# A change to a kernel

A Trainium2 kernel in raw Bass. Each change is traced through the code before it is run; then its result is given, and at the end why.

## The inputs

From the reference program:

~~~python
D_MODEL = 1024
BATCH = 1
SEQ = 1024
DEPTH = 1
DEC_BATCH = 1
DEC_SEQ = 64
PAST_LEN = 1024
CHUNK = 64
Q_BLOCK = 128
H_A = 8
DH_A = 64
H_B = 4
DH_B = 64
DV_B = 2 * DH_B
W_A = H_A * DH_A
W_B = H_B * DV_B
D_FF = 2816
CONV_W = 3
EPS = 1e-6
LAYER_IDX = 1
LAMBDA_INIT = 0.8 - 0.6 * math.exp(-0.3 * (LAYER_IDX - 1))
ALIBI_SLOPES = np.array([2.0 ** (-8.0 * (i + 1) / H_B) for i in range(H_B)], dtype=np.float32)
SPLIT_POINTS = [W_A, 2 * W_A, 3 * W_A, 3 * W_A + H_A,
                3 * W_A + H_A + W_B, 3 * W_A + H_A + 2 * W_B, 3 * W_A + H_A + 3 * W_B,
                3 * W_A + H_A + 3 * W_B + D_MODEL]
N_IN = 3 * W_A + H_A + 3 * W_B + 2 * D_MODEL
kernel_name = 'hybrid_fox_diff_convffn_stream_step'
_drawn_inputs = setup_inputs
def setup_inputs(seed: int = 0) -> dict:
    key = jax.random.key(seed)
    keys = jax.random.split(key, 28)
    def n(i, shape, scale):
        return scale * jax.random.normal(keys[i], shape, jnp.float32)
    return {
        'x_prompt': n(0, (BATCH, SEQ, D_MODEL), 1.0),
        'x_sample': n(1, (DEC_BATCH, DEC_SEQ, D_MODEL), 1.0),
        'cache_a_k': n(2, (DEC_BATCH, PAST_LEN, H_A, DH_A), 1.0),
        'cache_a_v': n(3, (DEC_BATCH, PAST_LEN, H_A, DH_A), 1.0),
        'cache_a_logf': jax.nn.log_sigmoid(2.0 + n(4, (DEC_BATCH, PAST_LEN, H_A), 1.0)),
        'cache_b_k': n(5, (DEC_BATCH, PAST_LEN, H_B, 2, DH_B), 1.0),
        'cache_b_v': n(6, (DEC_BATCH, PAST_LEN, H_B, DV_B), 1.0),
        'state_ffn_conv': n(7, (DEC_BATCH, CONV_W - 1, 2 * D_FF), 1.0),
        'g_attn': 1.0 + n(8, (D_MODEL,), 0.1),
        'w_in': n(9, (D_MODEL, N_IN), D_MODEL ** -0.5),
        'b_f': 2.0 + n(10, (H_A,), 0.5),
        'qn_a': 1.0 + n(11, (DH_A,), 0.1),
        'kn_a': 1.0 + n(12, (DH_A,), 0.1),
        'qn_b': 1.0 + n(13, (DH_B,), 0.1),
        'kn_b': 1.0 + n(14, (DH_B,), 0.1),
        'lambda_q1': n(15, (DH_B,), 0.1),
        'lambda_k1': n(16, (DH_B,), 0.1),
        'lambda_q2': n(17, (DH_B,), 0.1),
        'lambda_k2': n(18, (DH_B,), 0.1),
        'subln_b': 1.0 + n(19, (DV_B,), 0.1),
        'w_oa': n(20, (W_A, D_MODEL), W_A ** -0.5),
        'w_ob': n(21, (W_B, D_MODEL), W_B ** -0.5),
        'w_out': n(22, (D_MODEL, D_MODEL), D_MODEL ** -0.5),
        'g_ffn': 1.0 + n(23, (D_MODEL,), 0.1),
        'w_up': n(24, (D_MODEL, 2 * D_FF), D_MODEL ** -0.5),
        'conv_w': n(25, (CONV_W, 2 * D_FF), CONV_W ** -0.5),
        'conv_b': n(26, (2 * D_FF,), 0.01),
        'w_down': n(27, (D_FF, D_MODEL), D_FF ** -0.5),
    }
def setup_inputs(seed=0):
    import zlib
    import numpy as np
    out = dict(_drawn_inputs(seed))
    spreads = {}
    factors = {'cache_a_logf': 4.407, 'qn_a': 3.28, 'lambda_k2': 4.028, 'conv_b': 8.0}
    for name, (base, spread) in spreads.items():
        noise = np.random.default_rng([zlib.crc32(name.encode()), seed]).standard_normal(out[name].shape)
        drawn = base * np.exp(spread * noise) if base else spread * noise
        out[name] = __import__('jax').numpy.asarray(drawn.astype(out[name].dtype))
    for name, factor in factors.items():
        out[name] = (out[name] * factor).astype(out[name].dtype)
    return out
~~~

## The kernel

This version passes the check below. Parts that the changes do not touch are left out, as marked.

~~~python
import math
from contextlib import ExitStack
import concourse.bass as bass
from concourse import mybir
F32 = mybir.dt.float32
F32R = mybir.dt.float32r
F16 = mybir.dt.float16
BF16 = mybir.dt.bfloat16
I32 = mybir.dt.int32
ALU = mybir.AluOpType
ACT = mybir.ActivationFunctionType
AX = mybir.AxisListType.X
P = 128
D = 1024
T_P = 1024
T_S = 64
T = T_P + T_S
PAST = 1024
KB = D // P
# ... lines 20 to 29 left out
EXPONENT = 0x7F800000
ONE_EXP = 1 << 23
# ... lines 32 to 39 left out
GROUPS = [8, 7, 7]
# ... lines 41 to 52 left out
def unit_plan(kind, nxt):
# ... lines 54 to 68 left out
    later = {"VS0": [("VB",)], "CS0": [("VCL",)], **({"V2": [("VA",)], "VT2": [("RD",)], "G02": [("SCALE",)]} if nxt else {})}
    for a, b in WEIGHTS_AFTER[nxt].items():
        then[a] = then.get(a, []) + [("H", b)]
        later[a] = later.get(a, []) + [("L", b)]
# ... lines 73 to 187 left out
def build(nc, ins, outs):
# ... lines 189 to 216 left out
    eps_t = small[:, 0:1]
# ... lines 218 to 238 left out
    ones_b = sb("ones_b", [P, P], BF16)
    peak_b = sb("peak_b", [P, 4], BF16)
    f_scl = sb("f_scl", [P, 32])
# ... lines 242 to 247 stand in the diff
    x_ss, x_rms, x_rs = (w_scl[:, 34 + 9 * i:43 + 9 * i] for i in range(3))
    last_inv = w_scl[:, 32:34]
    peak_w = sb("peak_w", [P, 8], BF16)
    xact = ExitStack()
    banks = [pb(f"bank{i}", [P, 512]) for i in range(2)]
    psS = pb("psS", [P, 3 * 512])
    psT = pb("psT", [P, 2 * 512])
# ... lines 255 to 269 left out
    gain_b = sb1("gain_b", [P, D])
    x_tm = sb1("x_tm", [P, NT, D])
# ... lines 272 to 279 left out
    rows = sb1("rows", [44, 8, P])
# ... lines 281 to 320 left out
    wraw3 = [sb3(f"wraw3_{s}", [P, KB, P]) for s in range(2)]
# ... lines 322 to 340 left out
    sums_out = [psT[:, 0:CHUNKS[0][1]], psT[:, 512:512 + CHUNKS[1][1]], psO[:, 0:CHUNKS[2][1]]]
# ... lines 342 to 345 left out
    sb5, _ = alloc(s5)
    x2s = [sb5(f"x2_{'hl'[h]}", [P, KB, T], F16) for h in range(2)]
    ub = [sb5(f"u{i}", [P, NT * P + 8]) for i in range(2)]
    ct = [sb5(f"ct{i}", [P, TU - 2]) for i in range(2)]
    rstd4 = sb5("rstd4", [P, T])
    sb5("x2_pad", [P, KB * T - T - 2 * (NT * P + 8 + TU - 2)])
    sb5("x1_stays", [P, KB, T])
    gsp = [sb5(f"g_{'hl'[h]}", [P, max(GROUPS) - 1, T], F16) for h in range(2)]
    g_last = [sb5(f"glast_{'hl'[h]}", [P, T], F32R) for h in range(2)]
# ... lines 355 to 361 stand in the diff
    y_tm = [u[:, 0:NT * P].rearrange("p (t c) -> p t c", c=P) for u in ub]
    s5.close()
    s3.close()
    names = ("ld_vec ld_t0 ld_t1 ld_t2 ld_t3 ld_gain xe_a xe_d ld_small ld_clog lf_out c_out x_out "
             "idt cst dst msk vecT vecD xT_f sq_d ms_f sqrt1 xh_s xl_s xh_d pool1 "
             "fz_e fchain lf_d csum_d clT_f clT_e lfT_f lfT_e lam_v lam_a vpad "
             "wraw_s0 wraw_s1 wraw_s2 wraw_s3 wraw_s4 wh_d wl_d pj_f pj_d kcl_d s_f s_d p_d rd_d cb_d t_f th_d tl_d av_f o_d om_d "
# ... lines 369 to 375 stand in the diff
        if isinstance(value, int) and value <= 0:
            return
        e.wait_ge(S[name], value)
    def hold(e, name, value, own):
        if isinstance(value, int) and value <= 0:
            return
        e.wait_ge(S[name], value)
# ... lines 383 to 391 left out
    class Unit:
        def __init__(self, u, kind, nxt):
# ... lines 394 to 396 left out
            self.next_kind = None if not nxt else ("B" if kind == "B" or (isinstance(u, int) and u == 3) else "A")
# ... lines 398 to 410 left out
        def turned_after(self, i, m):
            g = self.grp[i, m]
            before = {n: t for t, n in self.grp.items()}.get(g - 1)
# ... lines 414 to 425 left out
    def _(sp):
# ... lines 427 to 487 left out
        for s in range(2):
            sp.dma_start(wraw3[s][:, 0:4, :], oa[0][s]).then_inc(S[f"w3_s{s}"], 16)
            sp.dma_start(wraw3[s][:, 4:8, :], ob[0][s]).then_inc(S[f"w3_s{s}"], 16)
        with sp.Fori(1, 4) as i:
            for s in range(2):
                sp.wait_ge(S["w3l"], i * 2 + (s - 1))
                sp.dma_start(wraw3[s][:, 0:4, :], oa[i][s]).then_inc(S[f"w3_s{s}"], 16)
                sp.dma_start(wraw3[s][:, 4:8, :], ob[i][s]).then_inc(S[f"w3_s{s}"], 16)
        with sp.Fori(4, 8) as i:
            for s in range(2):
                sp.wait_ge(S["w3l"], i * 2 + (s - 1))
                sp.dma_start(wraw3[s][:], wo[i - 4][s]).then_inc(S[f"w3_s{s}"], 16)
        base, f0 = 8, 0
        up = w_up.rearrange("(k p) (h j c) -> j h p k c", p=P, c=P, h=2)
        dn = w_down.rearrange("(k p) (i s c) -> i s p k c", p=P, c=P, s=2)
        for ng in GROUPS:
            with sp.Fori(0, ng) as i:
                for s in range(2):
                    sp.wait_ge(S["w3l"], i * 2 + (2 * base + s - 1))
                    sp.dma_start(wraw3[s][:], up[i + f0][s]).then_inc(S[f"w3_s{s}"], 16)
            base += ng
            with sp.Fori(0, 4) as i:
                for s in range(2):
                    sp.wait_ge(S["w3l"], i * 2 + (2 * base + s - 1))
                    sp.dma_start(wraw3[s][:, 0:ng, :], dn[i][s][:, f0:f0 + ng, :]).then_inc(S[f"w3_s{s}"], 16)
# ... lines 513 to 515 left out
    def _(pool):
        pool.dma_start(gain_b[:], g_attn.rearrange("(a d) -> a d", a=1).broadcast_to([P, D])).then_inc(S["ld_gain"], 16)
# ... lines 518 to 522 left out
        pool.memset(eps_t, EPS).then_inc(S["cst"], 1)
# ... lines 524 to 627 left out
        for name, value in (("lf_out", 32), ("st_v", 32 * 8), ("st_k", 32 * 8), ("edge_o", 32),
                            ("y_o0", 128), ("y_o1", 128)):
            pool.wait_ge(S[name], value)
    @block.tensor
    def _(pe):
# ... lines 633 to 649 left out
        def transposed(bank, src, tiles, tail_rows=T_S):
# ... lines 651 to 654 left out
        def job(name, n, idx, base_of, U=None, lo=0, hi=None):
            bank = bank_of(idx, U)
# ... lines 657 to 772 left out
        def body(U):
# ... lines 774 to 776 left out
            for it in U.plan:
# ... lines 778 to 810 left out
                elif it[0] == "T":
# ... lines 812 to 822 left out
                    if i == 8:
                        pe.sem_inc(S["hold_pe"], 1)
# ... lines 825 to 872 left out
        def merge(i):
            for s in range(2):
                n3 = i * 2 + s
                pe.wait_ge(S["w3l"], n3 + 1)
                begin = isinstance(i, int) and s == 0
# ... lines 878 to 880 left out
                for c, (c0, m) in enumerate(CHUNKS):
                    j = i * 6 + (3 * s + c)
                    if not isinstance(i, int) or j >= 2:
# ... lines 884 to 891 left out
        with pe.Fori(1, 4) as i:
# ... lines 893 to 900 left out
                           fb == 0 and part == 0, fb == KB - 1 and part == 1)
            r.then_inc(S["ms4_f"], 1)
# ... lines 903 to 908 stand in the diff
                j = 3 * fb + c
                if fb >= 6 and c == 2:
                    pe.wait_ge(S["onb"], 1)
                    spread_peaks(psS[:, fb - 6:fb - 5], fb - 6, fb - 5)
# ... lines 913 to 917 left out
        spread_peaks(psS[:, 2:3], 2, 3)
        blk, f0 = 2 * KB, 0
        for gi, ng in enumerate(GROUPS):
            pe.wait_ge(S["dn_free"], 24 * gi + 3)
            def up(i, h):
                pe.wait_ge(S["w3l"], i * 2 + (blk + h + 1))
                for c, (c0, m) in enumerate(CHUNKS):
                    x = 3 * h + c
                    pe.wait_ge(S["up_free"], i * 6 + (6 * f0 + x + 1))
# ... lines 927 to 933 stand in the diff
                for k in range(KB):
                    pe.wait_ge(S["x2l"], k + 1)
# ... lines 936 to 942 left out
                spread_peaks(psT[:, 0:1], 0, 4)
                up(0, 1)
            with pe.Fori(1 if gi == 0 else 0, ng) as i:
                up(i, 0)
                up(i, 1)
            f0 += ng
            blk += 2 * ng
            final = gi == len(GROUPS) - 1
            tops = psS[:, 1024:1026] if final else psT[:, 0:2]
            pe.wait_ge(S["gl_free"], f0)
            pe.wait_ge(S["up_free"], 6 * f0 + 6)
            def down(i):
                for s in range(2):
                    pe.wait_ge(S["w3l"], i * 2 + (blk + s + 1))
                    for c, (c0, m) in enumerate(CHUNKS):
                        x = 3 * s + c
                        pe.wait_ge(S["dn_free"], i * 6 + (24 * gi + x + 1))
                        split_product(ring_d[c][:, 0:m], w_f[s], gsp, range(ng - 1), slice(c0, c0 + m), 0, 3 * ng - 4)
# ... lines 961 to 967 stand in the diff
                            pe.transpose(psT[0:4 * FB, 512 * x:512 * x + P],
                                         edges[:, 2 * x:2 * x + 2, :].rearrange("p r b -> p (r b)"),
                                         ident[:]).then_inc(S["edgeT_f"], 1)
                    pe.wait_ge(S["gl_free"], f0 + 1)
                    for c, (c0, m) in enumerate(CHUNKS):
                        for x3, (a, b) in enumerate(PASSES):
                            r = mm(ring_d[c][:, 0:m], w_last[s][a][:], g_last[b][:, c0:c0 + m], False, x3 == 2)
                        r.then_inc(S["dn_f"], 1)
                    if final:
                        if s == 0:
                            pe.wait_ge(S["edgeT_e"], 2)
                        for part, out in enumerate((psT[:, 0:512], psT[:, 512:1024], psS[:, 0:512])):
                            x = 3 * s + part
                            pe.wait_ge(S["yT_free"], i * 6 + (x + 1))
                            if part == 0:
                                pe.wait_ge(S["dn_free"], i * 6 + (24 * gi + 3 * s + 6))
                            for j, t in enumerate(TGROUPS[part]):
                                n = T_S if t == 8 else P
                                r = pe.transpose(out[0:n, P * j:P * j + P], y_blk[s][:, P * t:P * t + n], ident[:])
                            r.then_inc(S["yT_f"], 1)
            down(0)
            with pe.Fori(1, 3) as i:
                down(i)
            down(3)
            blk += 8
    @block.scalar
    def _(act):
        def copy(out, in_, **kw):
            return act.activation(out, in_, ACT.Copy, **kw)
# ... lines 997 to 1000 left out
        def w_high(slot, home, batch, sem_name=None, value=None):
            if sem_name:
                act.wait_ge(S[sem_name], value)
            act.wait_ge(S["ws_d"], batch * 4 - 1)
            copy(wsp[slot][0][:], wraw[home], scale=w_scale[:, home:home + 1]).then_inc(S["wh_d"], 1)
        def evacuate(name, n, idx, base_of, U=None):
            bank = bank_of(idx, U)
# ... lines 1008 to 1010 left out
            if kind in ("F", "Q", "K", "V", "G0", "G1"):
                home = PROLOGUE_BLOCKS[kind][2] if U is None else U.home[kind]
                inverse = w_inv[:, home:home + 1]
# ... lines 1014 to 1053 left out
            elif kind in ("VS", "CS"):
                if U is not None:
                    act.wait_ge(S["vb_d" if kind == "CS" else "cb2_d"], U.u + 1)
# ... lines 1057 to 1063 left out
            elif kind in ("G0", "G1"):
# ... lines 1065 to 1067 left out
                if c == 0 and U.nxt:
                    act.wait_ge(S["norm_d"] if g == 1 else S["va_d"], U.u + 2)
                if c == 0 and g == 0 and not U.nxt:
                    act.wait_ge(S["gh2_d"], 1)
                if not U.nxt:
                    inverse = last_inv[:, g:g + 1]
                r = act.activation(gate_st[g][:, tok], src, ACT.Tanh, scale=inverse)
            elif kind == "OT":
                if c == 0:
                    act.wait_ge(S["vcl_d"], U.u + 1)
                    act.wait_ge(S["iv_d"], U.u + 1)
# ... lines 1079 to 1085 left out
        def norm_roots(U=None):
            act.wait_ge(S["ms_i"], 16 if U is None else U.u * 16 + 32)
            act.activation(root[:], meansq[:], ACT.Sqrt, bias=eps_t).then_inc(S["sq_rt"], 1)
        def split_qkv(U=None, parts=(0, 1, 2)):
# ... lines 1090 to 1103 left out
            for part in parts:
                if part == 2:
                    act.wait_ge(S["vb_d"], 1 if U is None else U.u + 2)
                    copy(v_hl[:, 0:8, 0, :], v_tm[:, 0:8, :], scale=v_scale).then_inc(S["sph_d"], 1)
# ... lines 1108 to 1110 left out
        def square(t):
# ... lines 1112 to 1117 left out
            act.activation(sq_t[t % 2][0:n], x_tm[0:n, t, :], ACT.Square, accum_out=x_ss[0:n, t:t + 1]).then_inc(S["sq_d"], 1)
# ... lines 1119 to 1158 left out
        for it in PROLOGUE_PLAN:
# ... lines 1160 to 1166 left out
            elif it[0] == "CLOG":
                act.wait_ge(S["clT_f"], 1)
                copy(clog[:], psT[0:H_A, 0:PAST]).then_inc(S["clT_e"], 1)
# ... lines 1170 to 1173 left out
            elif it[0] == "FORGET":
# ... lines 1175 to 1179 left out
                act.activation(fa[:], fa[:], ACT.Exp, scale=-1.0).then_inc(S["fz_e"], 1)
# ... lines 1181 to 1191 left out
        def body(U):
            u = U.u
            for it in U.plan:
# ... lines 1195 to 1197 left out
                elif it[0] == "VC":
                    act.wait_ge(S["ld_vc"], u * 16 + 16)
                    wait(act, "av_f", U.g0)
                    act.wait_ge(S["cb2_d"], u + 1)
                    copy(vc_hl[:, :, 0, :], vc_raw, scale=c_scale)
                    copy(v_hl[:, 8, 0, :], v_tm[:, 8, :], scale=c_scale).then_inc(S["vch_d"], 1)
                elif it[0] == "E":
                    i, = it[1:]
                    c, n, x = len(KEY_CHUNKS[i]) - 1, keys_of(i), U.turn(i)
                    for m in range(2):
                        low = 6 * x + 3 * m + c
                        act.wait_ge(S["s_d"], U.s0 + U.item[i, c, m])
                        act.activation(sc[x][m][:, 0:n], sc[x][m][:, 0:n], ACT.Exp, bias=smin[:, low:low + 1], scale=-1.0,
                                       accum_out=den[x][:, m:m + 1]).then_inc(S["p_d"], 1)
# ... lines 1212 to 1220 left out
                elif it[0] == "SQO":
# ... lines 1222 to 1224 left out
                    if g == 1:
                        act.wait_ge(S["iv_d"], u + 1)
                    else:
                        act.wait_ge(S["om_d"], g - 1 + (u * 9 - 36))
                    act.activation(junk[:], o_tm[:, i, :], ACT.Square, scale=c_inv if i == 8 else o_inv,
                                   accum_out=sumsq[:, i:i + 1]).then_inc(S["om_d"], 1)
                elif it[0] == "H":
                    name = it[1]
                    before = {"V": U.j0, "K": U.j0 + U.job.get("Q2", 0), "G0": U.j0 + U.job.get("K2", 0),
# ... lines 1234 to 1242 left out
                elif it[0] == "OFIN" and U.kind == "B":
                    act.wait_ge(S["ssq_d"], u - 3)
                    act.activation(rsub, sumsq, ACT.Sqrt, bias=eps_t, scale=1.0 / P).then_inc(S["rs_d"], 1)
# ... lines 1246 to 1255 left out
        def w3_high(s, loaded, sem_name, value):
            act.wait_ge(S[f"w3_s{s}"], loaded)
            wait(act, sem_name, value)
            copy(wsp3[s][0][:], wraw3[s][:]).then_inc(S["w3h"], 1)
# ... lines 1260 to 1271 left out
        def merge(i):
            for s in range(2):
                for c, (c0, m) in enumerate(CHUNKS):
                    j, x = i * 6 + (3 * s + c), (3 * s + c) % 2
                    act.wait_ge(S["mg_d"], j + 1)
                    if isinstance(i, int) and j == 0:
                        act.wait_ge(S["ol_d"], UNITS)
                    copy(ms[0][:, i * 2 + s, c0:c0 + m], mt[x][0][:, 0:m], scale=0.5).then_inc(S["m_h"], 1)
                w3_high(s, (i * 32 + 64) if (isinstance(i, int) and i < 3) or not isinstance(i, int) else 144,
                        "mg_f", i * 6 + (3 * s + 3))
        merge(0)
        with act.Fori(1, 3) as i:
# ... lines 1284 to 1287 left out
        def square4(fb):
            act.wait_ge(S["x1_d"], 3 * fb + 3)
            wait(act, "ms4_f", fb - 1)
            act.activation(sq4[fb % 2][:], x1[:, fb, :], ACT.Square).then_inc(S["sq4_d"], 1)
            act.wait_ge(S["sq4_d"], fb + 1)
# ... lines 1293 to 1298 stand in the diff
        for fb in range(KB):
            if fb < KB - 1:
                square4(fb)
            if fb < 6:
                w3_high(fb % 2, 128 + 16 * (fb // 2 + 2), "wo_f", 3 * fb + 3)
            else:
                act.wait_ge(S["wo_f"], 3 * fb + 3)
                act.wait_ge(S["fs_d"], 3 * (fb - 5))
# ... lines 1307 to 1309 left out
        for k in range(KB):
            copy(x2s[0][:, k, :], x1[:, k, :], scale=x_gain[:, k:k + 1]).then_inc(S["x2h"], 1)
            if k == 1:
                square4(KB - 1)
        act.wait_ge(S["ms4_f"], KB)
        for c, (c0, n) in enumerate(CHUNKS):
# ... lines 1316 to 1327 stand in the diff
                    act.wait_ge(S["state_d"], i * 2 + (2 * f0 + h + 1))
                    act.wait_ge(S["up_free"], i * 6 + (6 * f0 + 3 * h + 9))
                    act.wait_ge(S["gl_free"], i + (f0 + 1))
# ... lines 1331 to 1349 stand in the diff
                else:
# ... lines 1351 to 1359 stand in the diff
            if final:
# ... lines 1361 to 1376 stand in the diff
                            act.wait_ge(S["yT_f"], i * 6 + (3 * s + part + 1))
                            bank = (psT[:, 0:512], psT[:, 512:1024], psS[:, 0:512])[part]
                            whole = 3 if part < 2 else 2
                            r = copy(y_tm[s][:, 3 * part:3 * part + whole, :],
                                     bank[:, 0:whole * P].rearrange("p (t c) -> p t c", c=P))
# ... lines 1382 to 1396 stand in the diff
        chain = [0]
        def link(ins, name="fchain"):
# ... lines 1399 to 1405 left out
        def scaled_rest(out, in_, scale, high):
            return dve.scalar_tensor_tensor(out, in_, scale, high, ALU.mult, ALU.subtract)
        dve.memset(one_t, 1.0)
        dve.memset(ones_b[:], 1.0).then_inc(S["onb"], 1)
        def w_low(slot, home, number):
            dve.wait_ge(S["wh_d"], number)
            scaled_rest(wsp[slot][1][:], wraw[home], w_scale[:, home:home + 1], wsp[slot][0][:]).then_inc(S["wl_d"], 1)
        def w_peak(home, loaded):
            dve.wait_ge(S[f"wraw_s{home}"], loaded * 16)
            dve.tensor_reduce(out=peak_w[:, home:home + 1], in_=wraw[home].rearrange("p k c -> p (k c)"), axis=AX,
                              op=ALU.max, apply_absolute_value=True).then_inc(S["wa_d"], 1)
        def power_of(top, scale, inverse, found, steps, before, headroom):
            dve.tensor_scalar(top, found, 2.0 ** -100, None, ALU.max).then_inc(S[steps], 1)
            dve.wait_ge(S[steps], before + 1)
            dve.tensor_scalar(top.bitcast(I32), top.bitcast(I32), EXPONENT, None, ALU.bitwise_and).then_inc(S[steps], 1)
            dve.wait_ge(S[steps], before + 2)
            dve.tensor_scalar(inverse.bitcast(I32), top.bitcast(I32), float(-headroom * ONE_EXP), None, ALU.add)
            dve.tensor_scalar(scale.bitcast(I32), top.bitcast(I32), -1.0, float((254 + headroom) * ONE_EXP),
                              ALU.mult, ALU.add).then_inc(S[steps], 1)
            dve.wait_ge(S[steps], before + 3)
        def w_power(number, found, batch, more):
            lo, hi = batch
            dve.wait_ge(S["wp_f"], number)
            power_of(w_top[:, lo:hi], w_scale[:, lo:hi], w_inv[:, lo:hi], found[:, 0:hi - lo], "ws_d", number * 4 - 4, 14)
            dve.tensor_tensor(w_inv[:, lo:hi], w_inv[:, lo:hi], more, ALU.mult).then_inc(S["ws_d"], 1)
# ... lines 1431 to 1486 left out
        dve.tensor_reduce(out=lamt[:, 128:130], in_=lamt[:, 0:128].rearrange("p (a d) -> p a d", a=2),
                          axis=AX, op=ALU.add).then_inc(S["lam_v"], 1)
# ... lines 1489 to 1506 left out
        def scale_of(found, scale, inverse, n0, p_inverse):
            top = scl[:, 1:2]
            for n, step in enumerate((
# ... lines 1510 to 1513 left out
                step().then_inc(S["scd"], 1)
                dve.wait_ge(S["scd"], n0 + n + 1)
            dve.tensor_scalar(scale.bitcast(I32), top.bitcast(I32), -1.0, float(268 * ONE_EXP), ALU.mult, ALU.add)
            return dve.tensor_scalar(inverse, inverse, p_inverse, None, ALU.mult).then_inc(S[found], 1)
        def peak_of_v(U=None):
            dve.wait_ge(S["pj_d"], J1["V2"] if U is None else U.j0 + U.job["V2"])
            dve.tensor_reduce(out=v_peak, in_=zv[:, 0:T_P], axis=AX, op=ALU.max,
                              apply_absolute_value=True).then_inc(S["va_d"], 1)
# ... lines 1522 to 1525 left out
        def cached_k_low(n, bank, c):
            dve.wait_ge(S["pj_d"], n)
            rest(kcs[1][:, 512 * c:512 * c + 512], bank[:], kcs[0][:, 512 * c:512 * c + 512]).then_inc(S["kcl_d"], 1)
# ... lines 1529 to 1585 left out
        def body(U):
# ... lines 1587 to 1589 left out
            for it in U.plan:
# ... lines 1591 to 1596 left out
                    dve.tensor_copy(o_inv, v_inv).then_inc(S["iv_d"], 1)
# ... lines 1598 to 1605 left out
                elif it[0] == "CA":
                    dve.wait_ge(S["ld_vc"], u * 16 + 16)
                    dve.tensor_reduce(out=scl[:, 4:5], in_=vc_raw.rearrange("p t c -> p (t c)"), axis=AX, op=ALU.max,
                                      apply_absolute_value=True)
                    dve.tensor_reduce(out=scl[:, 5:6], in_=v_tm[:, 8, :], axis=AX, op=ALU.max,
                                      apply_absolute_value=True).then_inc(S["cm_d"], 1)
                    dve.wait_ge(S["cm_d"], u + 1)
                    dve.tensor_tensor(c_peak, scl[:, 4:5], scl[:, 5:6], ALU.max).then_inc(S["ca_d"], 1)
# ... lines 1614 to 1629 left out
                elif it[0] == "S":
# ... lines 1631 to 1633 left out
                    for m in range(2):
# ... lines 1635 to 1647 left out
                        dve.tensor_tensor_reduce(out=sc[x][m][:, k0:k0 + n], in0=psS[:, b:b + n], in1=term, scale=1.0,
                                                 scalar=smin[:, low - 1:low] if c else 3e38, op0=ALU.add, op1=ALU.min,
                                                 accum_out=smin[:, low:low + 1]).then_inc(S["s_d"], 1)
                elif it[0] == "C":
# ... lines 1652 to 1663 left out
                    dve.scalar_tensor_tensor(sc[x][0][:, 0:n], sc[x][1][:, 0:n], rd[:, 0:1], sc[x][0][:, 0:n],
                                             ALU.mult, ALU.add).then_inc(S["cb_d"], 1)
# ... lines 1666 to 1675 left out
                elif it[0] == "AV":
# ... lines 1677 to 1683 left out
                    dve.tensor_reduce(out=o_tm[rows_o, i, w * m:w * m + w],
                                      in_=psO[rows_o, 0:2 * w].rearrange("p (a d) -> p d a", a=2),
                                      axis=AX, op=ALU.add).then_inc(S["o_d"], 1)
# ... lines 1687 to 1704 left out
                elif it[0] == "OFIN":
# ... lines 1706 to 1710 left out
                    dve.tensor_tensor(sumsq, sumsq, inv0[:], ALU.mult).then_inc(S["ssq_d"], 1)
# ... lines 1712 to 1729 left out
        def w3_low(s, number):
            dve.wait_ge(S["w3h"], number)
            rest(wsp3[s][1][:], wraw3[s][:], wsp3[s][0][:]).then_inc(S["w3l"], 1)
# ... lines 1733 to 1738 left out
        def merge(i):
            for s in range(2):
                for c, (c0, m) in enumerate(CHUNKS):
# ... lines 1742 to 1750 left out
                    dve.tensor_tensor(mt[x][0][:, 0:m], mt[x][0][:, 0:m], mt[x][1][:, 0:m], ALU.add).then_inc(S["mg_d"], 1)
# ... lines 1752 to 1756 left out
        with dve.Fori(0, 4) as i:
# ... lines 1758 to 1761 left out
        def peak(s, loaded):
            dve.wait_ge(S[f"w3_s{s}"], loaded)
            dve.tensor_reduce(out=peak_b[:, s:s + 1], in_=wraw3[s][:].rearrange("p k c -> p (k c)"), axis=AX,
                              op=ALU.max, apply_absolute_value=True).then_inc(S["fp_d"], 1)
        def power_scale(found, before, top, scale, inverse, bank, done):
            dve.wait_ge(S["fp_f"], found)
            dve.tensor_scalar(top, bank, 2.0 ** -100, None, ALU.max).then_inc(S[done], 1)
            dve.wait_ge(S[done], before + 1)
            dve.tensor_scalar(top.bitcast(I32), top.bitcast(I32), EXPONENT, None, ALU.bitwise_and).then_inc(S[done], 1)
            dve.wait_ge(S[done], before + 2)
            dve.tensor_scalar(inverse.bitcast(I32), top.bitcast(I32), float(-14 * ONE_EXP), None, ALU.add)
            dve.tensor_scalar(scale.bitcast(I32), top.bitcast(I32), -1.0, float(268 * ONE_EXP), ALU.mult, ALU.add
                              ).then_inc(S[done], 1)
        def up_scale(s, found, steps, bank):
            power_scale(found, steps, f_top[:, s:s + 1], f_scale[:, s:s + 1], f_next[:, s:s + 1], bank[:, s:s + 1], "fs_d")
        def up_low(s):
            scaled_rest(w_f[s][1], wraw3[s][:], f_scale[:, s:s + 1], w_f[s][0]).then_inc(S["w3l"], 1)
# ... lines 1779 to 1792 stand in the diff
                        ).then_inc(S["w3l"], 1)
        for fb in range(KB):
            if fb >= 6:
                peak(fb - 6, 128 + 16 * 5)
            for c, (c0, m) in enumerate(CHUNKS):
# ... lines 1798 to 1801 left out
                dve.tensor_tensor(x1[:, fb, c0:c0 + m], banks[j % 2][:, 0:m], x_in[fb % 2][:, c0:c0 + m],
                                  ALU.add).then_inc(S["x1_d"], 1)
                dve.wait_ge(S["x1_d"], j + 1)
                r = dve.tensor_reduce(out=x_peaks[:, j:j + 1], in_=x1[:, fb, c0:c0 + m], axis=AX, op=ALU.max,
                                      apply_absolute_value=True)
            if fb >= 6:
                up_scale(fb - 6, fb - 5, 3 * (fb - 6), psS)
# ... lines 1809 to 1812 left out
            else:
                if fb == KB - 1:
# ... lines 1815 to 1820 left out
                    dve.tensor_reduce(out=peak_b[:, 2:3], in_=x_peaks[:], axis=AX, op=ALU.max,
                                      apply_absolute_value=True).then_inc(S["fp_d"], 1)
# ... lines 1823 to 1825 left out
                    take_inverse(6)
# ... lines 1827 to 1830 left out
        dve.wait_ge(S["x1_d"], 3 * KB)
        for k in range(KB):
            dve.wait_ge(S["x2h"], k + 1)
# ... lines 1834 to 1840 stand in the diff
            dve.memset(ub[h][:, 0:2], 0.0).then_inc(S["pads"], 1)
            dve.memset(ct[h][:, 0:2], 0.0).then_inc(S["pads"], 1)
        dve.sem_inc(S["u_free"], 2)
        dve.sem_inc(S["gl_free"], 1)
        blk, f0 = 2 * KB, 0
        for gi, ng in enumerate(GROUPS):
            def pair_of(i, follows, later):
                pp = blk // 2 - KB
                dve.wait_ge(S["fi_d"], i + (pp + 1))
                for h in range(2):
                    dve.wait_ge(S["u_free"], i * 2 + (2 * f0 + h + 1))
                    inv = f_inv[:, h:h + 1]
                    for c, (c0, m) in enumerate(CHUNKS):
# ... lines 1854 to 1859 left out
                        else:
                            dve.scalar_tensor_tensor(ub[h][:, c0 + 2:T_P + 2], src[:, 0:T_P - c0], inv, rstd4[:, c0:T_P],
                                                     ALU.mult, ALU.mult)
                            r = dve.scalar_tensor_tensor(ub[h][:, T_P + 4:TU], src[:, T_P - c0:m], inv, rstd4[:, T_P:T],
# ... lines 1864 to 1875 stand in the diff
                                             ALU.mult, ALU.add).then_inc(S["c1_d"], 1)
                    gap = TU - 2 - T_P
                    dve.tensor_copy(edges[:, :, b].rearrange("p (a r) -> p a r", r=2),
# ... lines 1879 to 1881 left out
                    dve.scalar_tensor_tensor(ct[h][:], ub[h][:, 0:TU - 2], taps[0][:, bass.ds(b, 1)], ct[h][:],
                                             ALU.mult, ALU.add).then_inc(S["u_free"], 1)
                    if h == 0:
                        dve.wait_ge(S["w3h"], i * 2 + (blk + 3))
                        if follows == "up":
                            up_low(0)
                        else:
                            down_low(0, ng)
                if follows == "up":
                    dve.wait_ge(S["w3h"], i * 2 + (blk + 4))
# ... lines 1892 to 1895 left out
                if follows == "up":
                    steps = 4 * (f0 - gi)
                    dve.wait_ge(S["gm_d"], i + (f0 + 1))
                    dve.tensor_reduce(out=g_found, in_=ct[1][:], axis=AX, op=ALU.max, apply_absolute_value=True
                                      ).then_inc(S["gx_d"], 1)
                    dve.wait_ge(S["gx_d"], i * 4 + (steps + 1))
                    power_of(g_top, g_scale, g_inv[:, bass.ds(i, 1)], g_found, "gx_d", i * 4 + (steps + 1), 14)
# ... lines 1903 to 1912 stand in the diff
                    scaled_rest(gsp[1][:, i, T_P:T], ct[1][:, T_P + 2:TU - 2], g_scale, gsp[0][:, i, T_P:T]
                                ).then_inc(S["gl_free"], 1)
# ... lines 1915 to 1921 stand in the diff
                pair_of(i, "up", "up")
            pair_of(ng - 2, "up", "down")
            pair_of(ng - 1, "down", "down")
            f0 += ng
            blk += 2 * ng
            final = gi == len(GROUPS) - 1
            tops = psS[:, 1024:1026] if final else psT[:, 0:2]
            def down(i, follows, later):
                pp = blk // 2 - KB
                dve.wait_ge(S["fi_d"], i + (pp + 1))
                for s in range(2):
                    for c, (c0, m) in enumerate(CHUNKS):
                        x = 3 * s + c
                        dve.wait_ge(S["dn_f"], i * 6 + (24 * gi + x + 1))
                        now = x1[:, i * 2 + s, c0:c0 + m]
                        out = y_blk[s][:, c0:c0 + m] if final else now
# ... lines 1938 to 1961 stand in the diff
            down(3, None if final else "up", None if final else "up")
            blk += 8
# ... lines 1964 to 1968 left out
_OUTS = [(1, T_P, D), (1, T_S, D),
# ... lines 1970 to 1987 left out
~~~

## The check

Each version is built for the chip and then run in the instruction-level simulator with its race detector on. The run must end, and the outputs must be finite and agree with the reference within bounds. A version can fail by a data race, a semaphore race, a deadlock, NaN or inf, wrong values, a read of memory that it has not written, or a refusal by the build. The simulator fills memory that was never written with NaN and refuses most reads of bytes that still belong to an earlier tile.

## Change 1, to the kernel above

~~~diff
--- before.py
+++ after.py
@@ -242,6 +242,7 @@
     f_top, f_scale, f_next, f_inv = (f_scl[:, 2 * i:2 * i + 2] for i in range(4))
     x_top, x_scale, x_inv = (f_scl[:, 8 + i:9 + i] for i in range(3))
     x_gain = f_scl[:, 16:24]
+    w_sum = f_scl[:, 24:26]
     x_peaks = sb("x_peaks", [P, 3 * KB])
     w_scl = sb("w_scl", [P, 64])
     w_top, w_scale, w_inv, w_more = (w_scl[:, 6 * i:6 * i + 6] for i in range(4))
@@ -355,7 +356,8 @@
     w_last = [[sb5(f"wlast_{'hl'[h]}{i}", [P, P], F32R) for h in range(2)] for i in range(2)]
     g_scl = sb5("g_scl", [P, 16])
     g_found, g_top, g_scale, g_inv = g_scl[:, 0:1], g_scl[:, 1:2], g_scl[:, 2:3], g_scl[:, 8:16]
-    sb5("g_stays", [P, (2 * max(GROUPS) * T - (max(GROUPS) - 1) * T - 2 * T - 4 * P - 16)])
+    squares = sb5("squares", [P, D], BF16)
+    sb5("g_stays", [P, (2 * max(GROUPS) * T - (max(GROUPS) - 1) * T - 2 * T - 4 * P - 16 - 512)])
     edges = sb5("edges", [P, 4, 2 * FB])
     edge_rows = sb5("edge_rows", [4 * FB, 2, P])
     y_blk = [c[:, 0:T] for c in ct]
@@ -369,7 +371,7 @@
              "rs_d of_d sq_rt rt_d norm_d sph_d spl_d vch_d vcl_d dch st_v st_k st_g0 st_g1 ld_vc ld_kc ld_cum "
              "w3_s0 w3_s1 w3h w3l oh_d ol_d mg_f mg_d ld_g gmul m_h m_l ld_xi0 ld_xi1 wo_f x1_d sq4_d sq4h sq4l "
              "ms4_f sqrt4 x2h x2l on4 ones_d up_f up_free u_free edge_d edge_o edgeT_f edgeT_e ct_a c1_d silu_d gm_d gh_d gl_free dn_f dn_free "
-             "hold_pe cm_d ssq_d va_d vb_d ca_d cb2_d scd iv_d gx_d rw_d "
+             "hold_pe cm_d ssq_d va_d vb_d ca_d cb2_d scd iv_d gx_d rw_d wq_d "
              "wa_d wp_f ws_d gs_d gh2_d fp_d fp_f fs_d fi_d xp_d xs_d onb dst_a dst_m idr ms_o ms_i rt_o rt_i state_d yT_f yT_free y_o0 y_o1 pads hold_dve hold_pool dchain").split()
     S = {n: sem(n) for n in names}
     def wait(e, name, value):
@@ -903,6 +905,9 @@
         def spread_peaks(out, n, number):
             pe.wait_ge(S["fp_d"], number)
             mm(out, ones_b[:], peak_b[:, n:n + 1], True, True).then_inc(S["fp_f"], 1)
+        def spread_next(out, n, number, read):
+            pe.wait_ge(S["fs_d"], read)
+            spread_peaks(out[:, n:n + 1], n, number)
         for fb in range(KB):
             pe.wait_ge(S["w3l"], KB + fb + 1)
             for c, (c0, m) in enumerate(CHUNKS):
@@ -927,7 +932,7 @@
                     split_product(ring_u[x][:, 0:m], w_f[h], x2s, range(KB), slice(c0, c0 + m)
                                   ).then_inc(S["up_f"], 1)
                     if c == 2:
-                        spread_peaks(psT[:, h:h + 1], h, i * 2 + (blk - 2 * KB + h + 4))
+                        spread_next(psT, h, i * 2 + (blk - 2 * KB + h + 4), i * 10 + (5 * (blk - 2 * KB + h + 4) - 18))
             if gi == 0:
                 pe.wait_ge(S["w3l"], blk + 1)
                 pe.wait_ge(S["up_free"], 6)
@@ -961,7 +966,7 @@
                         mm(ring_d[c][:, 0:m], w_f[s][PASSES[2][0]][:, ng - 2, :], gsp[PASSES[2][1]][:, ng - 2, c0:c0 + m],
                            False, False)
                         if c == 1 and not (final and isinstance(i, int) and i == 3):
-                            spread_peaks(tops[:, s:s + 1], s, i * 2 + (blk - 2 * KB + s + 4))
+                            spread_next(tops, s, i * 2 + (blk - 2 * KB + s + 4), i * 10 + (5 * (blk - 2 * KB + s + 4) - 18))
                     if final and isinstance(i, int) and i == 0 and s == 0:
                         pe.wait_ge(S["edge_d"], 2 * FB)
                         for x in range(2):
@@ -1293,6 +1298,14 @@
             copy(sq4s[fb % 2][0][:], sq4[fb % 2][:]).then_inc(S["sq4h"], 1)
         def up_high(s):
             copy(w_f[s][0], wraw3[s][:], scale=f_scale[:, s:s + 1]).then_inc(S["w3h"], 1)
+        def square_sum(s, loaded, number, rows, name=None, value=None):
+            act.wait_ge(S[f"w3_s{s}"], loaded)
+            if name:
+                act.wait_ge(S[name], value)
+            act.activation(squares[:, 0:rows * P], wraw3[s][:, 0:rows, :].rearrange("p k c -> p (k c)"), ACT.Square,
+                           accum_out=w_sum[:, s:s + 1]).then_inc(S["wq_d"], 1)
+            act.wait_ge(S["wq_d"], number - 3)
+            copy(peak_b[:, s:s + 1], w_sum[:, s:s + 1]).then_inc(S["fp_d"], 1)
         def down_high(s, ng):
             copy(w_f[s][0][:, 0:ng - 1, :], wraw3[s][:, 0:ng - 1, :], scale=f_scale[:, s:s + 1])
             copy(w_last[s][0][:], wraw3[s][:, ng - 1, :], scale=f_scale[:, s:s + 1]).then_inc(S["w3h"], 1)
@@ -1316,12 +1329,17 @@
             act.activation(rstd4[:, c0:c0 + n], sums_out[c], ACT.Sqrt, bias=eps_t).then_inc(S["sqrt4"], 1)
         act.sem_inc(S["yT_free"], 3)
         act.wait_ge(S["pads"], 4)
+        act.activation(f_scl[:, 27:28], eps_t, ACT.Silu)
+        square_sum(0, 64 + 16 * 10, 4, KB)
         pair, f0 = 8, 0
         state = cstate.rearrange("p (r b) -> p b r", r=2)
         for gi, ng in enumerate(GROUPS):
             if gi:
                 act.wait_ge(S["dn_f"], 24 * gi)
-            def pair_of(i, more):
+            def pair_of(i, follows, later):
+                pp = pair - KB
+                if follows == "up":
+                    square_sum(1, i * 16 + (64 + 16 * (pp + 10)), i * 2 + (2 * pp + 5), KB)
                 for h in range(2):
                     act.wait_ge(S["u_free"], i * 2 + (2 * f0 + h + 1))
                     copy(ub[h][:, T_P + 2:T_P + 4], state[:, i + (f0 + FB * h), :]).then_inc(S["state_d"], 1)
@@ -1331,19 +1349,19 @@
                     b = i + (f0 + FB * h)
                     act.activation(ct[h][:], ub[h][:, 2:TU], ACT.Identity, scale=taps[2][:, bass.ds(b, 1)],
                                    bias=cbias[:, bass.ds(b, 1)]).then_inc(S["ct_a"], 1)
-                    if h == 1 and not more:
+                    if h == 0 and follows == "down":
+                        square_sum(1, 64 + 16 * (i + pp + 10), i * 2 + (2 * pp + 5), ng - 1, "rw_d", 8 * gi + 2)
+                    if h == 1 and follows != "up":
                         act.wait_ge(S["u_free"], i * 2 + (2 * f0 + 3))
                         act.activation(ct[0][:], ct[0][:], ACT.Silu).then_inc(S["silu_d"], 1)
-                    act.wait_ge(S[f"w3_s{h}"], i * 16 + (64 + 16 * (pair + 2)))
-                    act.wait_ge(S["fs_d"], i * 6 + (6 * pair + 3 * h + 9 - 48))
-                    if more:
+                    act.wait_ge(S["fs_d"], i * 10 + (10 * pp + 5 * h + 11))
+                    if follows == "up":
                         up_high(h)
                     else:
                         down_high(h, ng)
-                if more:
+                if follows == "up":
                     act.wait_ge(S["u_free"], i * 2 + (2 * f0 + 3))
                     act.activation(ct[0][:], ct[0][:], ACT.Silu).then_inc(S["silu_d"], 1)
-                if more:
                     act.wait_ge(S["gx_d"], i * 4 + (4 * (f0 - gi) + 4))
                     copy(gsp[0][:, i, 0:T_P], ct[1][:, 0:T_P], scale=g_scale)
                     copy(gsp[0][:, i, T_P:T], ct[1][:, T_P + 2:TU - 2], scale=g_scale).then_inc(S["gh_d"], 1)
@@ -1351,9 +1369,15 @@
                     act.wait_ge(S["gm_d"], i + (f0 + 1))
                     copy(g_last[0][:, 0:T_P], ct[1][:, 0:T_P])
                     copy(g_last[0][:, T_P:T], ct[1][:, T_P + 2:TU - 2]).then_inc(S["gh_d"], 1)
-            with act.Fori(0, ng - 1) as i:
-                pair_of(i, True)
-            pair_of(ng - 1, False)
+                if later == "up":
+                    square_sum(0, i * 16 + (64 + 16 * (pp + 11)), i * 2 + (2 * pp + 6), KB)
+                else:
+                    square_sum(0, 64 + 16 * (i + pp + 11), i * 2 + (2 * pp + 6), ng - 1, "rw_d",
+                               8 * gi + (1 if follows == "up" else 3))
+            with act.Fori(0, ng - 2) as i:
+                pair_of(i, "up", "up")
+            pair_of(ng - 2, "up", "down")
+            pair_of(ng - 1, "down", "down")
             pair += ng
             f0 += ng
             final = gi == len(GROUPS) - 1
@@ -1361,16 +1385,20 @@
                 for x in range(2):
                     act.wait_ge(S["edgeT_f"], x + 1)
                     copy(edge_rows[:, x, :], psT[0:4 * FB, 512 * x:512 * x + P]).then_inc(S["edgeT_e"], 1)
-            def down(i):
+            def down(i, follows, later):
+                pp = pair - KB
                 for s in range(2):
-                    if not (final and isinstance(i, int) and i == 3):
-                        act.wait_ge(S[f"w3_s{s}"], i * 16 + (64 + 16 * (pair + 2)))
+                    if follows:
                         act.wait_ge(S["dn_f"], i * 6 + (24 * gi + 3 * s + 3))
-                        act.wait_ge(S["fs_d"], i * 6 + (6 * pair + 3 * s + 9 - 48))
-                        if isinstance(i, int) and i == 3:
+                        act.wait_ge(S["fs_d"], i * 10 + (10 * pp + 5 * s + 11))
+                        if follows == "up":
                             up_high(s)
                         else:
                             down_high(s, ng)
+                    if s == 0 and follows == "up":
+                        square_sum(1, i * 16 + (64 + 16 * (pp + 10)), i * 2 + (2 * pp + 5), KB)
+                    elif s == 0 and follows:
+                        square_sum(1, i * 16 + (64 + 16 * (pp + 10)), i * 2 + (2 * pp + 5), ng - 1, "rw_d", i * 2 + (8 * gi + 4))
                     if final:
                         wait(act, f"y_o{s}", i * 32)
                         for part in range(3):
@@ -1382,15 +1410,18 @@
                             if part == 2:
                                 r = copy(y_tm[s][0:T_S, 8, :], bank[0:T_S, 2 * P:3 * P])
                             r.then_inc(S["yT_free"], 1)
+                if later == "up":
+                    square_sum(0, i * 16 + (64 + 16 * (pp + 11)), i * 2 + (2 * pp + 6), KB)
+                elif later == "down":
+                    square_sum(0, i * 16 + (64 + 16 * (pp + 11)), i * 2 + (2 * pp + 6), ng - 1, "rw_d", i * 2 + (8 * gi + 5))
             if final:
-                down(0)
-                with act.Fori(1, 3) as i:
-                    down(i)
-                down(3)
+                down(0, "down", "down")
+                down(1, "down", "down")
             else:
-                with act.Fori(0, 3) as i:
-                    down(i)
-                down(3)
+                with act.Fori(0, 2) as i:
+                    down(i, "down", "down")
+            down(2, "down", None if final else "up")
+            down(3, None if final else "up", None if final else "up")
             pair += 4
     @block.vector
     def _(dve):
@@ -1779,14 +1810,25 @@
         def take_inverse(steps, kind="up"):
             dve.wait_ge(S["fs_d"], steps)
             dve.tensor_scalar(f_inv, f_next, x_inv if kind == "up" else 1.0, None, ALU.mult).then_inc(S["fi_d"], 1)
-        def down_peak(s, loaded, ng, number):
+        def root_scale(s, found, before, bank):
+            top, scale, inverse = f_top[:, s:s + 1], f_scale[:, s:s + 1], f_next[:, s:s + 1]
+            dve.wait_ge(S["fp_f"], found)
+            dve.tensor_scalar(top, bank[:, s:s + 1], 2.0 ** -100, None, ALU.max).then_inc(S["fs_d"], 1)
+            dve.wait_ge(S["fs_d"], before + 1)
+            dve.tensor_scalar(top.bitcast(I32), top.bitcast(I32), EXPONENT, None, ALU.bitwise_and).then_inc(S["fs_d"], 1)
+            dve.wait_ge(S["fs_d"], before + 2)
+            dve.tensor_scalar(top.bitcast(I32), top.bitcast(I32), -0.5, float(204 * ONE_EXP), ALU.mult, ALU.add
+                              ).then_inc(S["fs_d"], 1)
+            dve.wait_ge(S["fs_d"], before + 3)
+            dve.tensor_scalar(scale.bitcast(I32), top.bitcast(I32), EXPONENT, None, ALU.bitwise_and).then_inc(S["fs_d"], 1)
+            dve.wait_ge(S["fs_d"], before + 4)
+            dve.tensor_scalar(inverse.bitcast(I32), scale.bitcast(I32), -1.0, float(254 * ONE_EXP), ALU.mult, ALU.add
+                              ).then_inc(S["fs_d"], 1)
+        def scale_rows(s, loaded, ng):
             dve.wait_ge(S[f"w3_s{s}"], loaded)
             rows = wraw3[s][:, 0:ng - 1, :]
             dve.tensor_tensor(rows, rows, g_inv[:, 0:ng - 1].rearrange("p (k a) -> p k a", a=1).broadcast_to([P, ng - 1, P]),
                               ALU.mult).then_inc(S["rw_d"], 1)
-            dve.wait_ge(S["rw_d"], number)
-            dve.tensor_reduce(out=peak_b[:, s:s + 1], in_=rows.rearrange("p k c -> p (k c)"), axis=AX,
-                              op=ALU.max, apply_absolute_value=True).then_inc(S["fp_d"], 1)
         def down_low(s, ng):
             scaled_rest(w_f[s][1][:, 0:ng - 1, :], wraw3[s][:, 0:ng - 1, :], f_scale[:, s:s + 1], w_f[s][0][:, 0:ng - 1, :])
             scaled_rest(w_last[s][1][:], wraw3[s][:, ng - 1, :], f_scale[:, s:s + 1], high_of(w_last[s][0][:])
@@ -1834,7 +1876,6 @@
             scaled_rest(x2s[1][:, k, :], x1[:, k, :], x_gain[:, k:k + 1], x2s[0][:, k, :]).then_inc(S["x2l"], 1)
             if k == 3:
                 square_low(KB - 1)
-        peak(0, 64 + 16 * 10)
         dve.wait_ge(S["sqrt4"], 3)
         link(dve.reciprocal(rstd4[:], rstd4[:]))
         for h in range(2):
@@ -1864,12 +1905,9 @@
                                                          ALU.mult, ALU.mult)
                         r.then_inc(S["up_free"], 1)
                         if c == 2:
-                            up_scale(h, i * 2 + (2 * pp + h + 4), i * 6 + (6 * pp + 3 * h + 6), psT)
-                    if h == 0:
-                        if follows == "up":
-                            peak(1, i * 16 + (64 + 16 * (pp + 10)))
-                        else:
-                            down_peak(1, 64 + 16 * (i + pp + 10), ng, 8 * gi + 2)
+                            root_scale(h, i * 2 + (2 * pp + h + 4), i * 10 + (10 * pp + 5 * h + 6), psT)
+                    if h == 0 and follows == "down":
+                        scale_rows(1, 64 + 16 * (i + pp + 10), ng)
                     b = i + (f0 + FB * h)
                     dve.wait_ge(S["ct_a"], i * 2 + (2 * f0 + h + 1))
                     dve.scalar_tensor_tensor(ct[h][:], ub[h][:, 1:TU - 1], taps[1][:, bass.ds(b, 1)], ct[h][:],
@@ -1903,10 +1941,8 @@
                 else:
                     dve.wait_ge(S["w3h"], i * 2 + (blk + 4))
                     down_low(1, ng)
-                if later == "up":
-                    peak(0, i * 16 + (64 + 16 * (pp + 11)))
-                else:
-                    down_peak(0, 64 + 16 * (i + pp + 11), ng, 8 * gi + (1 if follows == "up" else 3))
+                if later == "down":
+                    scale_rows(0, 64 + 16 * (i + pp + 11), ng)
                 dve.wait_ge(S["gh_d"], i + (f0 + 1))
                 if follows == "up":
                     scaled_rest(gsp[1][:, i, 0:T_P], ct[1][:, 0:T_P], g_scale, gsp[0][:, i, 0:T_P])
@@ -1915,7 +1951,7 @@
                 else:
                     rest(g_last[1][:, 0:T_P], ct[1][:, 0:T_P], g_last[0][:, 0:T_P])
                     rest(g_last[1][:, T_P:T], ct[1][:, T_P + 2:TU - 2], g_last[0][:, T_P:T]).then_inc(S["gl_free"], 1)
-                take_inverse(i * 6 + (6 * pp + 12), follows)
+                take_inverse(i * 10 + (10 * pp + 16), follows)
             if gi == 0:
                 pair_of(0, "up", "up")
             with dve.Fori(1 if gi == 0 else 0, ng - 2) as i:
@@ -1938,24 +1974,20 @@
                         dve.scalar_tensor_tensor(out, ring_d[x % 3][:, 0:m], f_inv[:, s:s + 1], now, ALU.mult, ALU.add
                                                  ).then_inc(S["dn_free"], 1)
                         if follows and c == 0:
-                            up_scale(s, i * 2 + (2 * pp + s + 4), i * 6 + (6 * pp + 3 * s + 6), tops)
+                            root_scale(s, i * 2 + (2 * pp + s + 4), i * 10 + (10 * pp + 5 * s + 6), tops)
                     if follows:
                         dve.wait_ge(S["w3h"], i * 2 + (blk + 3 + s))
                         if follows == "up":
                             up_low(s)
                         else:
                             down_low(s, ng)
-                        if s == 0 and follows == "up":
-                            peak(1, i * 16 + (64 + 16 * (pp + 10)))
-                        elif s == 0:
-                            down_peak(1, i * 16 + (64 + 16 * (pp + 10)), ng, i * 2 + (8 * gi + 4))
+                        if s == 0 and follows == "down":
+                            scale_rows(1, i * 16 + (64 + 16 * (pp + 10)), ng)
                 if follows:
                     dve.wait_ge(S["dn_free"], i * 6 + (24 * gi + 9))
-                    take_inverse(i * 6 + (6 * pp + 12), follows)
-                if later == "up":
-                    peak(0, i * 16 + (64 + 16 * (pp + 11)))
-                elif later == "down":
-                    down_peak(0, i * 16 + (64 + 16 * (pp + 11)), ng, i * 2 + (8 * gi + 5))
+                    take_inverse(i * 10 + (10 * pp + 16), follows)
+                if later == "down":
+                    scale_rows(0, i * 16 + (64 + 16 * (pp + 11)), ng)
             with dve.Fori(0, 2) as i:
                 down(i, "down", "down")
             down(2, "down", None if final else "up")
~~~

### Trace

**Step 1. The hunks.**
- `w_sum = f_scl[:, 24:26]`: two new columns of `f_scl`.
- `squares`: BF16 [P, 1024] in s5, with `g_stays` shortened by 512 words.
- `wq_d`: a new semaphore.
- PE: `spread_next` adds a wait on `fs_d` before a spread, in `up` and `down` (psT, or psS 1024:1026).
- ACT: `square_sum` writes `squares`, `w_sum`, `peak_b` and increments `wq_d`, `fp_d`. A dummy Silu writes `f_scl[:, 27:28]`.
- ACT `pair_of`/`down`: new arguments, new `fs_d` counts, the `w3_s` waits moved into `square_sum`.
- DVE: `root_scale` (five `fs_d` steps) replaces `up_scale` in the loops. `scale_rows` is `down_peak` without the reduction. The `peak` calls for blocks from number 4 on go.

**Step 2. Space and names.** 1024 bf16 values are 2048 bytes, or 512 fp32 words, so `edges` keeps its offset. `squares` starts 9T + 528 words into a 16T region. `f_scl` has 32 columns and the printed slices stop at 24. Columns 24, 25 and 27 collide with nothing printed. The printed name list is 156 long with `wq_d`. The earlier tensor under `squares` is in left-out lines; the first write does follow `wo_f` 24 and `ms4_f` 8, so the output projection's and the norm's matmuls are done.

**Step 3. Is the new arithmetic right?** `ones_b` sums `peak_b` over partitions, giving the block's sum of squares. With exponent field E, the mask leaves E·2^23. Then −0.5 and 204·2^23 give (408−E)·2^22, which is exact in fp32. For E from 27 up it is at most 381·2^22, below 2^31. Masking gives field S = floor(204 − E/2). For `w_up`, the sum is about 131072/1024 = 128, E = 134, S = 137, scale 2^10. Since |w| is below 2^((e+1)/2), the scaled weight is below about 2^14 and fits fp16. The inverse field 254 − S is exactly 1/scale. Weights near 32 leave a residual near 2^-6, which the low half still resolves. The bf16 rounding of the sum moves the bound by under one percent. For down, the sum covers rows 0..ng−2, the rows `scale_rows` multiplied; row ng−1 goes to F32R `w_last`. Values hold.

**Step 4. `fs_d` counts.** The prologue leaves 6 (`up_scale` twice). `root_scale` number N=4+2pp+h has `before` = 10pp+5h+6: 6 for N=4, 11 for N=5, 16 for N=6. ACT waits `10 * pp + 5 * h + 11`: 11, 16, 21. `take_inverse` waits 16 after the first pair. At `down(0)` of group 0, pp=8: before 86, ACT 91, inverse 96. All match, because `pair` and `blk` step by ng and 4 pairs alike.

**Step 5. Can PE write psT's bank while DVE reads the neighbour column?** Columns 0 and 1 share a bank, and `fp_d` now comes from ACT, so DVE order no longer protects it. `spread_next` waits 5N−18. For N=5 that is 7, the first increment of `root_scale` 4, whose `before` is 6. For N=6, with i=1, 10+20−18 = 12 = 11+1. Only the first instruction of `root_scale` reads PSUM, and it carries that increment. In `down`, s=0 at pp=8 has N=20 and waits 82 = 81+1. The one unguarded spread, N=4, needs `fp_d` 4, issued by ACT after its Sqrt reads of `sums_out`. The Trainium skill's PSUM page raises an error for two engines in one bank × quadrant; these waits keep them apart.

**Step 6. Can `fp_d` 4 from ACT arrive before 3 from DVE?** ACT's `pads` wait of 4 precedes `square_sum`. The `pads` memsets follow every DVE `fp_d` increment on a strict FIFO. Ordered.

**Step 7. Hazards inside `square_sum`.** `wq_d` ≥ number−3: N=4 waits 1, N=5 waits 2. The copy reads `w_sum` after the accumulation landed, which covers the same-engine read after write. From N=6 on, `peak_b[:, s]` for N was last read by PE for N−2. ACT has waited for that scale: for N=6, `fs_d` 11 and 16 were passed. For N=4 and N=5 the prologue `fs_d` waits 3 and 6 cover it. The same chain covers rewriting `w_sum`, and the previous `wq_d` wait covers `squares`. Output bf16, accumulator fp32, SBUF operands: legal on ACT.

**Step 8. The moved load waits.** `w3_s0` reaches 128 after merge, 192 after `wo`, 208 for up block 0, 224 for block 1. `square_sum(0, 224)` matches block 1, whose load needs `w3l` 17, that is block 0's first low half. `square_sum(1)` in pair 0 also waits 224; that load needs `w3l` 18, also from the prologue. In pair i the tail waits for block i+2, loaded after `w3l` 2i+19, which is `up_low(0)` of this pair, already fed by ACT's `up_high(0)`. `up_high` needs no load wait of its own, since the same block's `square_sum` ran earlier on ACT. DVE's low halves follow `w3h`. A new load waits on `w3l`, after both readers.

**Step 9. `rw_d`.** DVE order in a group: pair ng−2 tail gives 1, pair ng−1 gives 2 then 3, `down(0)` 4, 5, `down(1)` 6, 7, `down(2)` 8. ACT waits 1; 2, 3; `i * 2 + 4` and `i * 2 + 5` for i=0,1; then 8. Eight per group agrees with `8 * gi`. Final `down(2)` has no later call on either engine, and `down(3)` neither; PE skips the spread at i == 3.

**Step 10. Cycles?** Pair ng−1: ACT issues Identity h=0, then waits `rw_d` 2. DVE does `scale_rows(1)` before it waits `ct_a`, so it does not need ACT there. In the tail, DVE's `scale_rows(0)` precedes its `gh_d` wait, and ACT gives `gh_d` before waiting `rw_d`. In `down` s=1, PE's spread needs ACT's `square_sum(1)`, which needs `dn_f` of s=0 (already issued), `root_scale` of s=0, and `scale_rows(1)` after `down_low(0)`. None depends on PE's s=1 work. In the final group, ACT's tail sum follows its y copies, whose transposes PE issues before entering the next i. No cycle closes.

**Step 11. `f_scale` and `f_next` reuse.** `root_scale` for the next block of slot s runs after DVE's low half of the same slot, itself after `w3h`. `f_next` is rewritten only after the `fi_d` wait. Both orders stand.

**Step 12. Weighing.** No fault was met. The riskiest new access is PE's spread into psT beside DVE's read in the same bank, closed by `pe.wait_ge(S["fs_d"], read)`. The residual doubt is what lies under `squares` in unseen lines. The forecast is that the check passes.

Verdict before the run: it passes the check (chance of passing: 88 in 100).

### Result

The version passed the check. It also gave the right result on a Trainium2 chip.

## Why change 1 passed

A near version failed with a data race:

~~~text
PsumBankConflict: PSUM bank conflict (core 0): PE WRITE(psT) and the earlier DVE READ(psT) both use PSUM bank 5, partitions 0-31, and nothing orders them: the earlier instruction is DVE instruction #1607 and engine PE is only synchronized with DVE instructions through #1602.
[cut]
~~~

From that version to this one:

~~~diff
--- before.py
+++ after.py
@@ -906,4 +906,7 @@
             pe.wait_ge(S["fp_d"], number)
             mm(out, ones_b[:], peak_b[:, n:n + 1], True, True).then_inc(S["fp_f"], 1)
+        def spread_next(out, n, number, read):
+            pe.wait_ge(S["fs_d"], read)
+            spread_peaks(out[:, n:n + 1], n, number)
         for fb in range(KB):
             pe.wait_ge(S["w3l"], KB + fb + 1)
@@ -930,5 +933,5 @@
                                   ).then_inc(S["up_f"], 1)
                     if c == 2:
-                        spread_peaks(psT[:, h:h + 1], h, i * 2 + (blk - 2 * KB + h + 4))
+                        spread_next(psT, h, i * 2 + (blk - 2 * KB + h + 4), i * 10 + (5 * (blk - 2 * KB + h + 4) - 18))
             if gi == 0:
                 pe.wait_ge(S["w3l"], blk + 1)
@@ -964,5 +967,5 @@
                            False, False)
                         if c == 1 and not (final and isinstance(i, int) and i == 3):
-                            spread_peaks(tops[:, s:s + 1], s, i * 2 + (blk - 2 * KB + s + 4))
+                            spread_next(tops, s, i * 2 + (blk - 2 * KB + s + 4), i * 10 + (5 * (blk - 2 * KB + s + 4) - 18))
                     if final and isinstance(i, int) and i == 0 and s == 0:
                         pe.wait_ge(S["edge_d"], 2 * FB)
~~~

The easiest place to break is the spread matmul that PE writes into `psT[:, h:h + 1]` while DVE may still read the neighbour column in the same bank. `psS` takes three 2 KiB banks after the two of `banks`, so `psT` begins in bank 5, the bank that the message names.

Before change 1, DVE itself incremented `fp_d` in `peak` or `down_peak`, after the previous scale's steps, whose `fs_d` waits show that its PSUM read had completed. PE's `fp_d` wait therefore also covered that read. Now ACT increments `fp_d` in `square_sum`. In a pair with `follows == "up"`, `square_sum(1, ...)` comes before ACT waits for that pair's first `root_scale`, so PE's `fp_d` wait no longer covers DVE's read of column 0.

`pe.wait_ge(S["fs_d"], read)` restores the order. With `read` = 5N−18, spread 5 waits 7: `root_scale` 4 starts from `before` 6, and its first instruction is the only one that reads PSUM. Spread 20 waits 82, that is 81 + 1.

The near version differs only in lacking this wait at the two call sites. Its message reports PE's write to psT against an earlier DVE read, with PE synchronized through #1602 and the read at #1607. The read is likely `root_scale`'s `ALU.max` of the bank. The rule, that two engines in one bank × quadrant must be ordered, comes from the PSUM page and the message.

The trace in hindsight. The forecast was right. Step 5 decided it: it asked whether DVE order still protects the bank once `fp_d` comes from ACT, and closed it with the new `fs_d` wait. Its values recount: 7 and 12 are each one above `before` 6 and 11, and 82 is one above 81.

The counts of steps 4, 8 and 9 also agree with the code: 11, 16, 21 for `fs_d`; 224 and `w3l` 17 and 18 for the loads; eight `rw_d` per group.

Step 2 rested on left-out lines for what lay under `squares`; the pass settles that doubt for the checker, and the run on a chip gave the right result.

To carry over. When the increment that announces an operand moves to another engine, check which accesses of the old engine that same wait also ordered, here a PSUM read in the bank that PE writes next. Then check that a new wait counts past exactly that read.
